# A change to a kernel

A Trainium2 kernel in raw Bass. Each change is traced through the code before it is run; then its result is given, and at the end why.

## The inputs

From the reference program:

~~~python
D_MODEL = 1024
BATCH = 1
SEQ = 256
DEPTH = 2
D_MIX = D_MODEL
W_GROUP = D_MIX // 4
HEAD_DIM = 64
ROT_DIM = HEAD_DIM // 4
ROPE_THETA = 500000.0
Q_BLOCK = 128
EPS = 1e-6
DSA_HEADS = W_GROUP // HEAD_DIM
IDX_HEADS = 8
IDX_DIM = 32
IDX_ROT = IDX_DIM // 4
DSA_TOPK = 256
NSA_HEADS = W_GROUP // HEAD_DIM
CMP_LEN = 32
CMP_STRIDE = 16
SLC_BLOCK = 64
SLC_TOPN = 16
WINDOW = 512
CONV_WIDTH = 3
POOL_GROUPS = 4
POOL_WINDOWS = (2, 4, 8, 16)
POOL_CH = W_GROUP // POOL_GROUPS
D_IN = sum(w for _, w in IN_SPLITS)
take_rows = jax.vmap(lambda a, i: a[i])
GRID_W = 64
CTX_LEN = 256
D_FF = 2816
GLA_HEADS = 4
GLA_DK = 64
GLA_DV = 128
GLA_QK = GLA_HEADS * GLA_DK
GLA_V = GLA_HEADS * GLA_DV
GLA_RANK = 16
GLA_TAU = 16.0
GLA_CHUNK = 64
MLA_HEADS = 4
MLA_D_NOPE = 128
MLA_D_ROPE = 64
MLA_D_V = 128
MLA_D_CQ = 384
MLA_D_CKV = 128
MLA_SCALE = (MLA_D_NOPE + MLA_D_ROPE) ** -0.5
NA_HEADS = 16
NA_HEAD_DIM = 64
NA_KH = 8
NA_KW = 16
ROPE_BASE = 10000.0
N_EVEN = (DEPTH + 1) // 2
def setup_inputs(seed=0):
    out = dict(first_inputs(seed))
    for name, value in second_inputs(seed + 1).items():
        if name != "x":
            out[name + "_2"] = value
    return out
def setup_inputs(seed=0):
    import zlib
    import numpy as np
    out = dict(_drawn_inputs(seed))
    spreads = {}
    factors = {'pe_cmp': 8.0,
     'gla_wg2_b_2': 2.948,
     'gla_norm_g_2': 8.0,
     'mla_q_norm_g_2': 8.0,
     'mla_kv_norm_g_2': 8.0,
     'na_rpb_2': 5.028}
    for name, (base, spread) in spreads.items():
        noise = np.random.default_rng([zlib.crc32(name.encode()), seed]).standard_normal(out[name].shape)
        drawn = base * np.exp(spread * noise) if base else spread * noise
        out[name] = __import__('jax').numpy.asarray(drawn.astype(out[name].dtype))
    for name, factor in factors.items():
        out[name] = (out[name] * factor).astype(out[name].dtype)
    return out
~~~

## The kernel

This version passes the check below. Parts that the changes do not touch are left out, as marked.

~~~python
from contextlib import ExitStack
import numpy as np
import concourse.bass as bass
from concourse import mybir
F32 = mybir.dt.float32
F32R = mybir.dt.float32r
ALU = mybir.AluOpType
ACT = mybir.ActivationFunctionType
AX = mybir.AxisListType.X
P = 128
D = 1024
KT = D // P
T = 256
DEPTH = 2
EPS = 1e-6
HD = 64
DFF = 2816
FH = DFF // P // 2
ALPHA = (2 * DEPTH) ** 0.25
TOPK = T // 4
NCMP = (T - 32) // 16 + 1
GC = 64
MLA_SCALE = 192.0 ** -0.5
# ... lines 24 to 39 left out
    after = {}
    for u in range(-1, 8):
        after[u] = []
# ... lines 43 to 111 left out
C2, C2_N = columns([("ropeM", 2 * T), ("gmask", 2 * P), ("reset", 2 * T)])
# ... lines 113 to 115 left out
class Idx:
# ... lines 117 to 124 left out
    def turn(self):
        return BANKED[self.base] // RING
# ... lines 127 to 137 left out
def build(nc, a):
# ... lines 139 to 144 left out
    with ctx:
# ... lines 146 to 157 left out
        X = fixed("X", [P, KT, 2 * T])
        xh = fixed("xh", [P, KT, 2 * T], F32R)
        xl = fixed("xl", [P, KT, 2 * T], F32R)
# ... lines 161 to 167 left out
        tiny = fixed("tiny", [P, 144])
# ... lines 169 to 171 left out
        ends = {}
        def phase(spec):
            out, o = {}, arena0
            for name, shape, *dt in spec:
                n = (int(np.prod(shape[1:])) * 4 + 31) // 32 * 32
                out[name] = nc.alloc_sbuf_tensor_at(name, shape, dt[0] if dt else F32, offset=o)
                o += n
                ends[name] = o
            assert o <= limit, (spec[0][0], o - limit)
            return out
        def cst(name, tab=None, at=None):
            at, tab = at or CONST, tab or const
            o, n = at[name]
            return tab[:, o:o + n]
        def vcol(name, i, n=1):
            o, _ = VEC[name]
            return vec[:, o + i:o + i + n]
        ident, ones = cst("ident"), cst("ones")
        PS = ctx.enter_context(nc.psum_tensor("PS", [P, 8, 512], F32))
# ... lines 191 to 196 left out
        chunk_used, cond_in, cond_ready = sig("chunk_used"), sig("cond_in"), sig("cond_ready")
# ... lines 198 to 200 left out
        b1 = phase([("CZ", [P, KT, 64]), ("TR", [P, 512]), ("c1", [P, C1_N]), ("MIX", [P, 8, T]), ("SM", [P, 2, 4, T]),
# ... lines 202 to 204 left out
        ff = phase([("HH", [P, FH, 2 * T], F32R), ("HL", [P, FH, 2 * T], F32R), ("SQ", [P, KT, 2 * T]),
                    ("HF", [P, 2, 2 * T]), ("SI", [P, 2, 2 * T]), ("NRM", [P, 4, 2 * T]), ("CBR", [P, 2, D])])
        assert ends["W2"] <= ends["NRM"]
        ev = phase([("c2", [P, C2_N]), ("Q", [P, 2, 2 * T]), ("K", [P, 2, 2 * T]), ("LK", [P, 2, 2 * T]),
# ... lines 209 to 216 stand in the diff
                    ("NV", [P, 4, 1024]), ("NP", [P, 4, 512]), ("NPT", [P, 4, 512])])
        def turns_of(name):
            n = next(r[1] for r in RUNS if r[0] == name)
            turns = (n - (START[name] + n == NSLABS)) // 4
            return turns if turns >= 2 else 0
        def runs_of(eng, name, step):
# ... lines 223 to 242 left out
        def split_hi(act, i, n):
            act.wait_ge(slab_full[i.slot], i.count(16, 16 * (i.turn + 1)))
            if i.base >= FIRST_LEN:
                act.wait_ge(slab_used, i.count(4, i.base - 1))
            act.activation(high(i)[:, 0:n], raw[:, i.slot, 0:n], ACT.Copy).then_inc(hi_done, 1)
        def split_lo(eng, i, n, who="dve"):
            eng.wait_ge(hi_done, i.count(4, HI[i.base] + 1))
            eng.tensor_tensor(low(i)[:, 0:n], raw[:, i.slot, 0:n], high(i)[:, 0:n].bitcast(F32),
                              ALU.subtract).then_inc(lo_done[who], 1)
# ... lines 252 to 270 left out
        def product(pe, out, i, tiles, rows=slice(0, P), ready=None):
            hi, rest_ = high(i), low(i)
# ... lines 273 to 326 left out
            def after(self, ins):
                self.n += 1
                ins.then_inc(self.sem, 1)
                self.eng.wait_ge(self.sem, self.n)
# ... lines 331 to 333 left out
        def inverse_root(ch, dve, out, ins):
            roots["dve"] += 1
            ins.then_inc(on["var_ready"], 1)
            dve.wait_ge(on["root_done"], roots["dve"])
            ch.after(dve.reciprocal(out, out))
        def act_root(act, out):
            roots["act"] += 1
            act.wait_ge(on["var_ready"], roots["act"])
            act.activation(out, out, ACT.Sqrt).then_inc(on["root_done"], 1)
        def bc(ap, n):
            return ap.unsqueeze(1).broadcast_to([ap.shape[0], n, ap.shape[1]])
# ... lines 345 to 353 left out
        ccol = lambda name: cst(name, c1, C1)
        def keys_of(u):
            kind, blk = UNITS[u]
# ... lines 357 to 367 stand in the diff
        ADA = ff["SQ"][:, :, :].rearrange("p (s a) n -> p s (a n)", s=CHUNK_RING)
        CBR = ff["CBR"]
        @block.sync
# ... lines 371 to 410 left out
        c2 = ev["c2"]
        W = ev["W"]
# ... lines 413 to 415 left out
        OA_ = ev["OA"]
        LOGS = (work(G_), OA_[:, 0:2, :])
        SUMS = (work(B_), OA_[:, 2:4, :])
# ... lines 419 to 425 stand in the diff
                s0 = START["eout" if m == 1 else "oout"]
                return [(Idx(s0 + n), slice(2 * n, 2 * n + 2)) for n in range(4)]
            s0 = START["ffo{1}{0}1".format(*FFN_STAGES[m])]
            return [(Idx(s0 + k), slice(k, k + 1)) for k in range(KT)]
        EARLY = {m: 6 if m in (1, 4) else 7 for m in range(6)}
        SQUARES = np.cumsum([0] + [5 if m in (1, 4) else KT for m in range(6)]).tolist()
        def hidden_before(m, half):
            return ([0, 2, 3, 5].index(m) * 2 + half) * FH
# ... lines 434 to 439 left out
        def act_modulate(act, m):
            for k in range(KT):
                act.wait_ge(on["x_chunk"], KT * m + k + 1)
                if k:
                    for cols, scale, shift in modulations(m):
                        mm = act.activation(SQ[:, k, cols], X[:, k, cols], ACT.Identity, bias=shift(k), scale=scale(k))
                    mm.then_inc(on["v_act"], 1)
                    act.wait_ge(on["v_act"], (KT - 1) * m + k)
# ... lines 448 to 453 left out
        def act_scale(act, m):
            act.wait_ge(on["xm_lo"], KT * (m + 1))
            act.activation(X[:, :, 0:WIDTH[m]], X[:, :, 0:WIDTH[m]], ACT.Copy, scale=ALPHA).then_inc(on["x_scaled"], 1)
# ... lines 457 to 550 left out
                dve.tensor_tensor(X[:, k, 0:n], X[:, k, 0:n], PS[:, 4, 0:n], ALU.subtract).then_inc(on["x_centred"], 1)
# ... lines 552 to 556 left out
            dve.tensor_scalar(mu, PS[:, 5, 0:nt], 1.0 / D, None, ALU.mult).then_inc(on["row_ready"], 1)
# ... lines 558 to 561 left out
            dve.tensor_scalar(var, var, 0.0, EPS, ALU.max, ALU.add).then_inc(on["var_ready"], 1)
# ... lines 563 to 638 left out
        def dve_ffn(dve, ch, m):
            l, f, j, n = FFN_STAGES[m]
            for half in range(2):
                h0 = hidden_before(m, half)
                def hidden(i, k):
# ... lines 644 to 657 left out
                    dve.tensor_tensor(hl, hf, hh.bitcast(F32), ALU.subtract).then_inc(on["h_lo"], 1)
# ... lines 659 to 669 left out
                if half and m in CHUNKS_END:
                    dve.wait_ge(chunk_used, CHUNKS_END[m])
                    for g in {0: (1, 2), 2: (3, 4), 3: (5,)}[m]:
                        cols = mod_columns(g)
                        o = VEC["adab"][0] + 24 * g
                        ch.after(dve.tensor_tensor(cols, cols, bl(vec[:, o:o + 24], 2), ALU.add))
# ... lines 676 to 793 stand in the diff
            act_modulate(act, 1)
            s0 = START["even"]
            def act_gate_logs(d):
                act.wait_ge(on["z_in"], d + 1)
                ch.after(act.activation(work(T1), work(T1), ACT.Exp))
                act.activation(work(T1), work(T1), ACT.Ln, bias=1.0).then_inc(on["z_ln"], 1)
            def act_gate_exps(d):
# ... lines 801 to 806 left out
                act.activation(work(QBS[d]), SUMS[d], ACT.Exp).then_inc(on["ge_done"], 1)
                act.activation(work(G_), LOGS[d], ACT.Exp)
                act.activation(tiny[:, o + 32:o + 48], tiny[:, o:o + 16], ACT.Exp).then_inc(on["ge_done"], 1)
# ... lines 810 to 813 left out
            for k in range(9):
# ... lines 815 to 820 left out
                if k == 5:
                    act.wait_ge(drained[1 - i.par], (i.d - 1) // 2 + 1)
                    act.activation(ml["VM"][:, :, :], ev["CQ"][:, :, :], ACT.Square).then_inc(on["cq_sq"], 1)
# ... lines 824 to 834 left out
            act.wait_ge(on["cq_ready"], 1)
            act.activation(CH, ev["CQ"][:, :, :], ACT.Copy).then_inc(on["cq_hi"], 1)
# ... lines 837 to 839 left out
            act.activation(ev["OA"][:, :, :], PS[:, 0:4, :], ACT.Copy).then_inc(on["oa_done"], 1)
            turned_keys(1)
            act.wait_ge(on["oa_done"], 2)
            act.activation(W[:, 0:4, :], ev["OA"][:, :, :], ACT.Square).then_inc(on["gq_sq"], 1)
            for k in range(7):
# ... lines 845 to 854 stand in the diff
            for i, chunks in last_slabs(m):
                dense(pe, i, 2, KT, xh, xl, 0, WIDTH[m], first_done=on["half_out"] if chunks.stop == KT else None)
            pe_sums(pe, m)
        def pe_even(pe):
            s0 = START["even"]
            def gate_inputs(d):
                o, _ = SML["wg2"]
                for ft in range(2):
                    r = slice(32 * d, 32 * d + 16)
                    mm = pe.matmul(PS[:, 4 + ft, :], sml[r, o + ft * P:o + (ft + 1) * P], ev["LK"][r, 0, :], start=True, stop=True)
                mm.then_inc(on["z_out"], 1)
            def turn_keys(d):
                pe.wait_ge(on["kq_ready"], d + 1)
                for ft in range(2):
                    for tt in range(4):
                        mm = pe.transpose(PS[:, 4 + ft, tt * P:(tt + 1) * P], W[:, 2 * G_ + ft, tt * P:(tt + 1) * P], ident)
                mm.then_inc(on["kd_t"], 1)
            for k in range(9):
                i = Idx(s0 + k)
                if k in (5, 6):
                    token_major(pe, i, 4, 256, xh, xl, KT)
                elif k == 0:
                    dense_pair(pe, i, 2 * T, KT)
                elif k > 1:
                    dense(pe, i, 2, KT, xh, xl, 0, 2 * T)
# ... lines 880 to 885 stand in the diff
                    pe.wait_ge(on["cq_sq"], 1)
                    for t in range(4):
                        for c in range(4):
                            at = t + 4 * (c // 3)
                            mm = pe.matmul(PS[:, 6, at:at + 1], ml["VM"][:, c, t * P:(t + 1) * P], ones[:, 0:1],
                                           start=c % 3 == 0, stop=c >= 2)
                    mm.then_inc(on["cq_sum"], 1)
                if k == 6:
                    pe.wait_ge(on["cq_rstd"], 1)
# ... lines 895 to 898 left out
                    mm.then_inc(on["cq_rows"], 1)
# ... lines 900 to 903 left out
            for d in range(2):
# ... lines 905 to 908 left out
                pe.wait_ge(on["qk_ready"], d + 1)
# ... lines 910 to 915 left out
                if d == 0:
                    pe.wait_ge(on["cq_ready"], 1)
                for c in ORDER[d][:7]:
                    cp, tt = c % 2, c // 2
                    rows = slice(cp * HD, cp * HD + HD)
# ... lines 921 to 933 left out
                pe.wait_ge(on["qb_ready"], d + 1)
# ... lines 935 to 942 left out
            pe.wait_ge(on["cq_lo"], 1)
            for k in range(3):
                dense(pe, Idx(START["uq"] + k), 2, 3, CH, CL, 0, 2 * T)
                if k == 0:
                    pe.wait_ge(on["gq_sq"], 1)
# ... lines 948 to 950 left out
                    mm.then_inc(on["gq_sum"], 1)
                if k == 2:
                    pe.wait_ge(on["gq_rstd"], 1)
                    for h in range(4):
                        for t in range(4):
                            o = 104 + 4 * h + t
                            mm = pe.matmul(PS[:, 4 + h, t * P:(t + 1) * P], tiny[:, o:o + 1].broadcast_to([P, P]), ident, start=True, stop=True)
                    mm.then_inc(on["gq_rows"], 1)
            for k in range(4):
                i = Idx(START["ukv"] + k)
                if k < 2:
                    slab_begin(pe, i)
                    for c in range(2):
                        mm = product(pe, PS[:, 2 * i.par + c, :], i, [(c * P, CH[:, 3, :], CL[:, 3, :])])
# ... lines 965 to 980 stand in the diff
            S, OA, CQ = ev["S"], ev["OA"], ev["CQ"]
            chunks = lambda t: t.rearrange("p f (c t) -> p (f c) t", t=GC)
            def gate_input(d):
                dve.wait_ge(on["z_out"], d + 1)
                for ft in range(2):
                    mm = dve.tensor_scalar(LOGS[d][:, ft, :], PS[:, 4 + ft, :], vcol("bg", 2 * d + ft), None, ALU.add)
# ... lines 987 to 992 left out
            def gate_sums(d):
# ... lines 994 to 1011 left out
                dve.tensor_tensor(g, bl(tot, GC), b, ALU.subtract).then_inc(on["ge_in"], 1)
                dve.wait_ge(on["ge_in"], 2 * d + 2)
            def gate_products(d):
                dve.wait_ge(on["ge_done"], 2 * d + 2)
                dve.tensor_tensor(work(G_), work(G_), ev["K"][:, :, :], ALU.mult).then_inc(on["kq_ready"], 1)
                dve.tensor_tensor(work(QE), work(QE), ev["Q"][:, :, :], ALU.mult)
                dve.tensor_tensor(work(KE), work(KE), ev["K"][:, :, :], ALU.mult).then_inc(on["qk_ready"], 1)
                dve.tensor_tensor(work(QBS[d]), work(QBS[d]), ev["Q"][:, :, :], ALU.mult).then_inc(on["qb_ready"], 1)
            for k in range(9):
                i = Idx(s0 + k)
                dve_ahead(dve, i)
                if k < 7:
# ... lines 1024 to 1026 left out
                    elif k in (1, 2):
                        mm = dve.tensor_copy(ev["K" if k == 1 else "LK"][:, :, :], banks(i, 2 * T))
                    elif k in (5, 6):
                        mm = dve.tensor_copy(ev["V"][:, :, 256 * (k - 5):256 * (k - 4)],
                                             banks(i, 512).rearrange("p a (b n) -> p (a b) n", b=2))
                    else:
                        mm = dve.tensor_copy(CQ[:, 2 * (k - 3):2 * (k - 3) + 2, :], banks(i, 2 * T))
                    mm.then_inc(drained[i.par], 1)
                if k == 3:
                    gate_input(0)
# ... lines 1037 to 1042 stand in the diff
                    dve.tensor_scalar(tiny[:, 108:112], PS[:, 6, 4:8], 1.0 / P, EPS, ALU.mult, ALU.add).then_inc(on["var_ready"], 1)
                    roots["dve"] += 1
                    gate_products(0)
                    dve.wait_ge(on["root_done"], roots["dve"])
                    dve.reciprocal(tiny[:, 104:112], tiny[:, 104:112]).then_inc(on["cq_rstd"], 1)
                if k == 6:
                    gate_input(1)
                if k == 7:
                    dve.wait_ge(on["cq_rows"], 1)
# ... lines 1052 to 1055 left out
                    mm.then_inc(on["cq_ready"], 1)
                    gate_sums(1)
            for d in range(2):
# ... lines 1059 to 1064 left out
                for n, c in enumerate(ORDER[d][:7]):
                    cp, tt = c % 2, c // 2
# ... lines 1067 to 1079 left out
                if d == 0:
                    gate_products(1)
                    dve.wait_ge(on["cq_hi"], 1)
                    dve.tensor_tensor(CL, CQ[:, :, :], CH.bitcast(F32), ALU.subtract).then_inc(on["cq_lo"], 1)
            dve.wait_ge(on["og_out"], 2)
            dve.tensor_tensor(OA[:, :, :], OA[:, :, :], PS[:, 0:4, :], ALU.add).then_inc(on["oa_done"], 1)
            dve.wait_ge(on["oa_done"], 2)
            QN, VM = ml["QN"], ml["VM"]
            for k in range(7):
# ... lines 1089 to 1094 left out
                    mm = dve.tensor_copy(ml["QR"][:, :, :], banks(i, 2 * T))
                elif k < 5:
                    mm = dve.tensor_copy(ml["KN"][:, 2 * (k - 3):2 * (k - 3) + 2, :], banks(i, 2 * T))
                else:
                    mm = dve.tensor_copy(VM[:, :, 256 * (k - 5):256 * (k - 4)],
                                         banks(i, 512).rearrange("p a (b n) -> p (a b) n", b=2))
                mm.then_inc(drained[i.par], 1)
                if k == 0:
                    dve.wait_ge(on["gq_sum"], 1)
                    dve.tensor_scalar(tiny[:, 104:120], PS[:, 4, 0:16], 1.0 / P, EPS, ALU.mult, ALU.add).then_inc(on["var_ready"], 1)
                    roots["dve"] += 1
                if k == 1:
                    dve.wait_ge(on["root_done"], roots["dve"])
# ... lines 1108 to 1131 stand in the diff
                act_ahead(act, i)
                act_squares(act, m, i, chunks)
            act_end(act, m)
        def dve_out(dve, ch, m, l, name):
            dve.wait_ge(on["x_scaled"], m + 1)
            for k in range(4):
                i = Idx(START[name] + k)
                dve_ahead(dve, i)
                for c in range(2):
                    if k == 3 and c == 0:
                        dve.wait_ge(on["half_out"], 1 if m == 1 else 2)
# ... lines 1143 to 1145 left out
                    if k == 3 and c == 0:
                        mm.then_inc(on["x6_ready"], 1)
# ... lines 1148 to 1150 left out
        def pe_pairs(pe):
            def scores(w):
                hp, blk = w // 2, w % 2
                if w >= 2:
                    pe.wait_ge(on["n_exp"], 2 * w - 2)
                for e in range(2):
                    r = slice(e * HD, e * HD + HD)
                    pe.matmul(PS[:, 2 * (w % 2) + e, :], od["NQ"][r, hp, blk * P:(blk + 1) * P], od["NK"][r, hp, :],
                              start=True, stop=True).then_inc(on["n_max"], 1)
            def turn(w):
                for e in range(2):
                    pe.wait_ge(on["n_norm"], 2 * w + e + 1)
                    if w:
                        pe.wait_ge(on["n_copy"], 2 * w + e - 1)
                    for kt in range(4):
                        mm = pe.transpose(PS[:, 4 + e, kt * P:(kt + 1) * P], od["NP"][:, 2 * (w % 2) + e, kt * P:(kt + 1) * P], ident)
                    mm.then_inc(on["n_tr"], 1)
            def output(w):
                hp, blk = w // 2, w % 2
                pe.wait_ge(on["n_copy"], 2 * w + 2)
                if hp >= 2 and blk == 0:
                    pe.wait_ge(on["n_lo"], hp - 1)
                for kt in range(4):
                    for e in range(2):
                        mm = pe.matmul(PS[e * HD:e * HD + HD, 6 + hp % 2, blk * P:(blk + 1) * P],
                                       od["NV"][:, kt, (2 * hp + e) * HD:(2 * hp + e + 1) * HD],
                                       od["NPT"][:, 2 * (w % 2) + e, kt * P:(kt + 1) * P], start=kt == 0, stop=kt == 3)
                mm.then_inc(on["n_pv"], 1)
# ... lines 1179 to 1187 left out
        def act_pairs(act):
            def exp(v):
                act.wait_ge(on["n_soft"], v + 1)
                if v >= 4:
                    act.wait_ge(on["n_tr"], v - 3)
                act.activation(od["NP"][:, v % 4, :], PS[:, v % 4, :], ACT.Exp, bias=tiny[:, v % 4:v % 4 + 1],
                               accum_out=tiny[:, 4 + v % 4:5 + v % 4]).then_inc(on["n_exp"], 1)
            def copy(v):
                act.wait_ge(on["n_tr"], v + 1)
                if v >= 4:
                    act.wait_ge(on["n_pv"], v // 2 - 1)
                act.activation(od["NPT"][:, v % 4, :], PS[:, 4 + v % 2, :], ACT.Copy).then_inc(on["n_copy"], 1)
            def hi(hp):
                act.wait_ge(on["n_pv"], 2 * hp + 2)
                act.activation(xh[:, hp, 0:T], PS[:, 6 + hp % 2, 0:T], ACT.Copy).then_inc(on["n_hi"], 1)
# ... lines 1203 to 1214 left out
        def dve_pairs(dve, ch):
            def maxima(v):
                w, e = v // 2, v % 2
                h, blk = 2 * (w // 2) + e, w % 2
                dve.wait_ge(on["n_max"], v + 1)
                o = PS[:, v % 4, 0:T].rearrange("p (r c) -> p r c", c=64)
                ch.after(dve.tensor_tensor(o, o, od["RPB"][:, h, 3 - 2 * blk:7 - 2 * blk, :], ALU.add))
                dve.tensor_reduce(tiny[:, v % 4:v % 4 + 1], PS[:, v % 4, :], AX, ALU.max, negate=True).then_inc(on["n_soft"], 1)
            def normal(v):
                dve.wait_ge(on["n_exp"], v + 1)
                r = tiny[:, 8 + v % 4:9 + v % 4]
                ch.after(dve.reciprocal(r, tiny[:, 4 + v % 4:5 + v % 4]))
                p = od["NP"][:, v % 4, :]
                dve.tensor_scalar(p, p, r, None, ALU.mult).then_inc(on["n_norm"], 1)
            def lo(hp):
                dve.wait_ge(on["n_hi"], hp + 1)
                dve.tensor_tensor(xl[:, hp, 0:T], PS[:, 6 + hp % 2, 0:T], xh[:, hp, 0:T].bitcast(F32), ALU.subtract)\
                    .then_inc(on["n_lo"], 1)
# ... lines 1233 to 1296 left out
        def _(pool):
# ... lines 1298 to 1307 left out
            for l in range(DEPTH):
# ... lines 1309 to 1330 left out
                lo, hi = slice(0, HD), slice(HD, P)
# ... lines 1332 to 1340 left out
                pool.tensor_tensor(W2[:, :, 16:], pm[:, :, :], DU[:, :, 16:], ALU.subtract).then_inc(on["pool_in"], 1)
# ... lines 1342 to 1347 left out
        def _(act):
# ... lines 1349 to 1354 left out
            def softmax_exp(l, u):
                n = keys_of(u)
                act.wait_ge(on["soft_max"], l * UN + u + 1)
                for g in range(4):
                    m = act.activation(b1["SM"][:, u % 2, g, 0:n], b1["SM"][:, u % 2, g, 0:n], ACT.Exp,
                                       bias=tiny[:, 8 * (u % 2) + g:8 * (u % 2) + g + 1],
                                       accum_out=tiny[:, 16 + 8 * (u % 2) + g:17 + 8 * (u % 2) + g])
                m.then_inc(on["exp_done"], 1)
            def block1(l):
# ... lines 1364 to 1438 left out
                for k in range(4):
                    i = Idx(s0 + PLAN.index(("out", k)))
                    act_ahead(act, i)
                    if l == DEPTH - 1 and k < 3:
# ... lines 1443 to 1445 left out
                        for c in CTX_PARTS[k]:
                            m = act.activation(xh[:, c, T:2 * T], X[:, c, T:2 * T], ACT.Identity, bias=mod[:, 0, 0, c, 1:2],
                                               scale=mod[:, 0, 1, c, 1:2])
# ... lines 1449 to 1477 left out
        def _(pe):
# ... lines 1479 to 1487 left out
            def scores(l, u):
                kind, blk = UNITS[u]
                if u >= 2:
                    pe.wait_ge(on["soft_max"], l * UN + u - 1)
                q = {"A": 0}.get(kind, 3)
                for g in range(4):
                    h = (g % 2) * 2 + g // 2
                    r = slice((h % 2) * HD, (h % 2) * HD + HD)
                    lhs = b1["QK"][r, q + h // 2, blk * P:(blk + 1) * P]
                    if kind == "C":
                        rhs = b1["KC"][r, 0, 0:NCMP]
                    else:
                        rhs = b1["QK"][r, {"A": 2, "S": 5, "W": 6}[kind], 0:keys_of(u)]
                    o = (h // 2) * T
                    m = pe.matmul(PS[:, 2 + (u % 2) * 2 + h % 2, o:o + keys_of(u)], lhs, rhs, start=True, stop=True)
                m.then_inc(on["scores_out"], 1)
# ... lines 1504 to 1613 left out
        def _(dve):
# ... lines 1615 to 1619 left out
            def soft1(l, u):
# ... lines 1621 to 1623 left out
                if kind == "A":
                    bias = b1["AB"][:, 0:P] if blk == 0 else b1["AB"][:, P:]
                elif kind == "C":
                    bias = ccol("cmpm")[:, 16 * blk:16 * blk + NCMP]
                else:
                    bias = ccol("tri")[:, P:2 * P] if blk == 0 else ccol("tri")
# ... lines 1630 to 1634 left out
                nm = tiny[:, 8 * (u % 2):8 * (u % 2) + 4]
                ch.after(dve.tensor_reduce(nm, s, AX, ALU.max, negate=True))
                dve.tensor_scalar(nm, nm, FLOOR, None, ALU.min).then_inc(on["soft_max"], 1)
# ... lines 1638 to 1648 left out
                dve.tensor_tensor(s, s, bl(r, n), ALU.mult).then_inc(on["p_ready"], 1)
# ... lines 1650 to 1684 left out
            def rope(l, j):
                t, nch, tab = ((b1["QI"], 3, "ropeI"), (b1["QK"], 7, "ropeA"))[j]
                dve.wait_ge(on["perms_done"], 3 * l + j + 1)
                cs = ccol(tab)
# ... lines 1689 to 1695 left out
            def rope_compressed(l):
                dve.wait_ge(on["perms_done"], 3 * l + 3)
                cs = ccol("ropeC")
# ... lines 1699 to 1705 left out
            def block1(l):
# ... lines 1707 to 1840 left out
                for k in range(4):
                    i = Idx(s0 + PLAN.index(("out", k)))
                    dve_ahead(dve, i)
                    if l == DEPTH - 1 and k < 3:
                        part = CTX_PARTS[k]
                        both = slice(part[0], part[-1] + 1)
# ... lines 1847 to 1864 left out
            dve_modulate(dve, 0, lambda k: dve.scalar_tensor_tensor(out=X[:, k, 0:T], in0=X[:, k, 0:T], scalar=vcol("fnorm", k),
                                                                    in1=tiny3[:, :], op0=ALU.mult, op1=ALU.mult))
# ... lines 1867 to 1885 left out
def rope_tables(pos_angles, head, rot, interleaved=False):
# ... lines 1887 to 1889 left out
    for p in range(P):
# ... lines 1891 to 1895 left out
        else:
            half = rot // 2
# ... lines 1898 to 1900 left out
def constants():
# ... lines 1902 to 1922 left out
    c2 = np.concatenate([cm, sm, same & (q[:, None] <= q[None, :]), same & (q[:, None] > q[None, :]), reset], 1)
# ... lines 1924 to 1929 left out
def pack(x, norm_w, w_in, w_out, conv_w, pe_cmp, w_cmp_k, w_cmp_v, pool_w, pool_scale, final_norm_w,
# ... lines 1931 to 1958 left out
    for l in range(DEPTH):
        for f, wi, wo in ((1, ffn1_w_in_2[l], ffn1_w_out_2[l]), (2, ffn2_w_in_2[l], ffn2_w_out_2[l])):
            for half in range(2):
                ms = range(half * FH, half * FH + FH)
                out[f"ffi{f}{l}{half}"] = np.stack([slab(wi, chunk(cols, m), chunk(cols, m) + DFF) for m in ms])
                rows = wo[half * FH * P:(half + 1) * FH * P]
# ... lines 1965 to 2013 left out
~~~

## The check

Each version is built for the chip and then run in the instruction-level simulator with its race detector on. The run must end, and the outputs must be finite and agree with the reference within bounds. A version can fail by a data race, a semaphore race, a deadlock, NaN or inf, wrong values, a read of memory that it has not written, or a refusal by the build. The simulator fills memory that was never written with NaN and refuses most reads of bytes that still belong to an earlier tile.

## Change 1, to the kernel above

~~~diff
--- before.py
+++ after.py
@@ -209,8 +209,8 @@
                     ("V", [P, 4, 512]), ("CQ", [P, 4, 2 * T]), ("RS", [P, 4, 2 * T]),
                     ("W", [P, 12, 2 * T]), ("KDT", [P, 2, 4, P]), ("S", [P, 8, 2, P]),
                     ("OA", [P, 4, 2 * T])])
-        ml = phase([("c2_", [P, C2_N]), ("PR", [P, 2, 512]), ("K_", [P, 2, 2 * T]), ("LK_", [P, 2, 2 * T]),
-                    ("PTM", [P, 2, 512]), ("V_", [P, 2, 512]), ("CQ_", [P, 4, 2 * T]),
+        ml = phase([("c2_", [P, C2_N]), ("PR", [P, 4, 512]), ("LK_", [P, 2, 2 * T]),
+                    ("PTM", [P, 4, 512]), ("CQ_", [P, 4, 2 * T]),
                     ("RS_", [P, 4, 2 * T]), ("SQ_", [P, 4, 2 * T]), ("QN", [P, 4, 2 * T]),
                     ("QR", [P, 2, 2 * T]), ("KN", [P, 4, 2 * T]), ("VM", [P, 4, 512])])
         od = phase([("nmask", [P, 64]), ("RPB", [P, 16, 7, 64]), ("NQ", [P, 8, T]), ("NK", [P, 8, 2 * T]),
@@ -357,11 +357,10 @@
             return NCMP if kind == "C" else P * (blk + 1)
         names = """xl_written mix_rest x_chunk v_done cz_zero tr_ready mod_cols late_in ctx_in kc_raw conv_done
                     sq_ready rms_in rms_out xm_written perms_done roped blk_ready idx_scores_out idx_relu idx_used scores_out
-                    soft_max exp_done p_ready pt_ready pt_copied pv_done o_taken pool_in pool_out var_ready root_done mixh_done x6_ready half_out x_centred row_ready row_out ln_all ln_sixth v_act cq_rstd cq_rows gq_rstd gq_rows qk_ready qb_ready n_max n_soft n_exp n_norm n_tr n_copy n_pv n_hi n_lo ctx_hi ctx_lo
+                    soft_max exp_done p_ready pt_ready pt_copied pv_done o_taken pool_in pool_out var_ready root_done mixh_done x6_ready half_out x_centred row_ready row_out ln_all ln_sixth v_act cq_rstd cq_rows gq_rstd gq_rows qk_ready qb_ready rk_out gq_read m_max m_soft m_exp m_norm m_tr m_copy m_pv m_hi m_lo n_max n_soft n_exp n_norm n_tr n_copy n_pv n_hi n_lo ctx_hi ctx_lo
                     mixl_done gates_e kc_ready rms_sum sc_ready mod_final xm_hi xm_lo x_scaled gate_act h_hi h_lo ln_sq ln_in
                     ln_sum z_out z_in z_ln ge_in ge_done kq_ready kd_t kdt_done att_out att_masked u_out s_ready og_out oa_done
-                    gq_sum gq_sq mg_hi mg_ready cq_sq cq_sum cq_ready cq_hi cq_lo qk2_ready rm_out c2_in c3_in fmax fsoft fexp
-                    fnorm ftr fcopy fpv fhi flo qkv_ready""".split()
+                    gq_sum gq_sq mg_hi mg_lo mg_ready cq_sq cq_sum cq_ready cq_hi cq_lo qk2_ready rm_out c2_in c3_in qkv_ready""".split()
         on = {n: sig(n) for n in names}
         block = ctx.enter_context(nc.Block())
         STAGE_OF = {base: m for m, steps in CHUNK_STEPS.items() for base, _ in steps}
@@ -419,7 +418,7 @@
         TINY = (0, 48)
         CH, CL = xh[:, 4:8, :], xl[:, 4:8, :]
         ORDER = ([4, 5, 6, 7, 0, 1, 2, 3], [7, 6, 5, 4, 3, 2, 1, 0])
-        MLA_UNITS = [(h, blk, 0) for h in range(4) for blk in range(2)] + [(h, blk, 1) for h in range(4) for blk in range(2)]
+        MLA_PAIRS = [(hp, blk, c) for c in range(2) for hp in range(2) for blk in range(2)]
         NA_PAIRS = 16
         def last_slabs(m):
             if m in (1, 4):
@@ -676,118 +675,123 @@
                         mod_scales(dve, g)
                 steps_of(f"ffo{f}{l}{half}", down)
             post_norm(dve, ch, m)
-        def unit_keys(units, u):
-            return (0, 2 * T) if units[u][2] == 0 else (T, 2 * T)
-        def groups(units, na):
-            step = 4 if na else 2
-            return {g * step + step - 1: g for g in range(len(units) // step)}
-        def pe_attend(pe, units, na, f0, g0, q_ap, k_ap, v_ap, pr, ptm):
-            def score(u):
-                h, blk, ctx_ = units[u]
-                k0, k1 = unit_keys(units, u)
-                if f0 + u >= 2 and u >= 2:
-                    pe.wait_ge(on["fexp"], f0 + u - 1)
-                pairs = q_ap(h, ctx_ * T + blk * P, k0, k1)
-                for n, (q, k) in enumerate(pairs):
-                    mm = pe.matmul(PS[:, u % 2, 0:k1 - k0], q, k, start=n == 0, stop=n == len(pairs) - 1)
-                mm.then_inc(on["fmax"], 1)
-            score(0)
-            score(1)
-            def turn(u):
-                k0, k1 = unit_keys(units, u)
-                pe.wait_ge(on["fnorm"], f0 + u + 1)
-                if u >= 2:
-                    pe.wait_ge(on["fcopy"], f0 + u - 1)
-                for kt in range((k1 - k0) // P):
-                    mm = pe.transpose(PS[:, 2 + u % 2, kt * P:(kt + 1) * P], pr[:, u % 2, kt * P:(kt + 1) * P], ident)
-                mm.then_inc(on["ftr"], 1)
-            def output(u):
-                h, blk, ctx_ = units[u]
-                k0, k1 = unit_keys(units, u)
-                pe.wait_ge(on["fcopy"], f0 + u + 1)
-                g = u // (4 if na else 2)
-                if g >= 2 and u % (4 if na else 2) == 0:
-                    pe.wait_ge(on["flo"], g0 + g - 1)
-                rows = slice((h % 2) * HD, (h % 2) * HD + HD) if na else slice(0, P)
+        def mla_keys(w):
+            return MLA_PAIRS[w][2] * T, 2 * T
+        def pe_mla(pe):
+            def scores(w):
+                hp, blk, c = MLA_PAIRS[w]
+                k0, k1 = mla_keys(w)
+                q = slice(c * T + blk * P, c * T + (blk + 1) * P)
+                if w >= 2:
+                    pe.wait_ge(on["m_exp"], 2 * w - 2)
+                for e in range(2):
+                    pe.matmul(PS[:, 2 * (w % 2) + e, 0:k1 - k0], ml["QN"][:, 2 * hp + e, q], ml["KN"][:, 2 * hp + e, k0:k1], start=True, stop=False)
+                for e in range(2):
+                    r = slice(e * HD, e * HD + HD)
+                    pe.matmul(PS[:, 2 * (w % 2) + e, 0:k1 - k0], ml["QR"][r, hp, q], ev["LK"][r, 1, k0:k1], start=False, stop=True)\
+                        .then_inc(on["m_max"], 1)
+            def turn(w):
+                k0, k1 = mla_keys(w)
+                for e in range(2):
+                    pe.wait_ge(on["m_norm"], 2 * w + e + 1)
+                    if w:
+                        pe.wait_ge(on["m_copy"], 2 * w + e - 1)
+                    for kt in range((k1 - k0) // P):
+                        mm = pe.transpose(PS[:, 4 + e, kt * P:(kt + 1) * P], ml["PR"][:, 2 * (w % 2) + e, kt * P:(kt + 1) * P], ident)
+                    mm.then_inc(on["m_tr"], 1)
+            def output(w):
+                hp, blk, c = MLA_PAIRS[w]
+                k0, k1 = mla_keys(w)
+                g = w // 2
+                pe.wait_ge(on["m_copy"], 2 * w + 2)
+                if g >= 2 and blk == 0:
+                    pe.wait_ge(on["m_lo"], g - 1)
                 nk = (k1 - k0) // P
-                for kt in range(nk):
-                    mm = pe.matmul(PS[rows, 4 + g % 2, blk * P:(blk + 1) * P], v_ap(h, k0 // P + kt),
-                                   ptm[:, u % 2, kt * P:(kt + 1) * P], start=kt == 0, stop=kt == nk - 1)
-                mm.then_inc(on["fpv"], 1)
-            for u in range(len(units)):
-                turn(u)
-                if u + 2 < len(units):
-                    score(u + 2)
-                if u:
-                    output(u - 1)
-            output(len(units) - 1)
-        def act_attend(act, units, na, f0, g0, scale, pr, ptm, chunk0):
-            ends = groups(units, na)
-            def exp(u):
-                k0, k1 = unit_keys(units, u)
-                act.wait_ge(on["fsoft"], f0 + u + 1)
-                if u >= 2:
-                    act.wait_ge(on["ftr"], f0 + u - 1)
-                act.activation(pr[:, u % 2, 0:k1 - k0], PS[:, u % 2, 0:k1 - k0], ACT.Exp, scale=scale,
-                               bias=tiny[:, u % 2:u % 2 + 1], accum_out=tiny[:, 2 + u % 2:3 + u % 2]).then_inc(on["fexp"], 1)
+                for e in range(2):
+                    for kt in range(nk):
+                        mm = pe.matmul(PS[:, 6 + g % 2, e * T + blk * P:e * T + (blk + 1) * P],
+                                       ml["VM"][:, k0 // P + kt, (2 * hp + e) * P:(2 * hp + e + 1) * P],
+                                       ml["PTM"][:, 2 * (w % 2) + e, kt * P:(kt + 1) * P], start=kt == 0, stop=kt == nk - 1)
+                mm.then_inc(on["m_pv"], 1)
+            scores(0)
+            scores(1)
+            for w in range(len(MLA_PAIRS)):
+                turn(w)
+                if w + 2 < len(MLA_PAIRS):
+                    scores(w + 2)
+                if w:
+                    output(w - 1)
+            output(len(MLA_PAIRS) - 1)
+        def act_mla(act):
+            n = len(MLA_PAIRS)
+            def exp(v):
+                k0, k1 = mla_keys(v // 2)
+                act.wait_ge(on["m_soft"], v + 1)
+                if v >= 4:
+                    act.wait_ge(on["m_tr"], v - 3)
+                act.activation(ml["PR"][:, v % 4, 0:k1 - k0], PS[:, v % 4, 0:k1 - k0], ACT.Exp, scale=MLA_SCALE,
+                               bias=tiny[:, v % 4:v % 4 + 1], accum_out=tiny[:, 4 + v % 4:5 + v % 4]).then_inc(on["m_exp"], 1)
+            def copy(v):
+                k0, k1 = mla_keys(v // 2)
+                act.wait_ge(on["m_tr"], v + 1)
+                if v >= 4:
+                    act.wait_ge(on["m_pv"], v // 2 - 1)
+                act.activation(ml["PTM"][:, v % 4, 0:k1 - k0], PS[:, 4 + v % 2, 0:k1 - k0], ACT.Copy).then_inc(on["m_copy"], 1)
             def hi(g):
-                size = 4 if na else 2
-                act.wait_ge(on["fpv"], f0 + (g + 1) * size)
-                ctx_ = units[g * size][2]
-                act.activation(xh[:, chunk0 + g % (8 if na else 4), ctx_ * T:ctx_ * T + T], PS[:, 4 + g % 2, 0:T], ACT.Copy)\
-                    .then_inc(on["fhi"], 1)
+                hp, blk, c = MLA_PAIRS[2 * g]
+                act.wait_ge(on["m_pv"], 2 * g + 2)
+                act.activation(xh[:, 4 + 2 * hp:6 + 2 * hp, c * T:(c + 1) * T], PS[:, 6 + g % 2, :].rearrange("p (e t) -> p e t", e=2),
+                               ACT.Copy).then_inc(on["m_hi"], 1)
             exp(0)
-            for u in range(len(units)):
-                if u + 1 < len(units):
-                    exp(u + 1)
-                k0, k1 = unit_keys(units, u)
-                act.wait_ge(on["ftr"], f0 + u + 1)
-                if u >= 2:
-                    act.wait_ge(on["fpv"], f0 + u - 1)
-                act.activation(ptm[:, u % 2, 0:k1 - k0], PS[:, 2 + u % 2, 0:k1 - k0], ACT.Copy).then_inc(on["fcopy"], 1)
-                if u - 1 in ends:
-                    hi(ends[u - 1])
-            hi(ends[len(units) - 1])
-        def dve_attend(dve, ch, units, na, f0, g0, scale, pr, chunk0):
-            ends = groups(units, na)
-            def maxima(u):
-                h, blk, ctx_ = units[u]
-                k0, k1 = unit_keys(units, u)
-                dve.wait_ge(on["fmax"], f0 + u + 1)
-                s = PS[:, u % 2, 0:k1 - k0]
-                if na:
-                    for half in range(2):
-                        r, rows = 2 * blk + half, slice(half * HD, half * HD + HD)
-                        o = PS[rows, u % 2, 0:T].rearrange("p (r c) -> p r c", c=64)
-                        mm = dve.tensor_tensor(o, o, od["RPB"][rows, h, 3 - r:7 - r, :], ALU.add)
-                    ch.after(mm)
-                nm = tiny[:, u % 2:u % 2 + 1]
-                mm = dve.tensor_reduce(nm, s, AX, ALU.max, negate=True)
-                if scale != 1.0:
-                    ch.after(mm)
-                    mm = dve.tensor_scalar(nm, nm, scale, None, ALU.mult)
-                mm.then_inc(on["fsoft"], 1)
+            exp(1)
+            for w in range(n):
+                for e in range(2):
+                    if w + 1 < n:
+                        exp(2 * w + 2 + e)
+                    copy(2 * w + e)
+                if 2 <= w < 6:
+                    act.wait_ge(on["mg_ready"], w - 1)
+                    act.activation(xh[:, w - 2, :], ev["OA"][:, w - 2, :], ACT.Copy).then_inc(on["mg_hi"], 1)
+                if w and w % 2 == 0:
+                    hi(w // 2 - 1)
+            hi(n // 2 - 1)
+        def dve_mla(dve, ch):
+            n = len(MLA_PAIRS)
+            def maxima(v):
+                k0, k1 = mla_keys(v // 2)
+                dve.wait_ge(on["m_max"], v + 1)
+                nm = tiny[:, v % 4:v % 4 + 1]
+                ch.after(dve.tensor_reduce(nm, PS[:, v % 4, 0:k1 - k0], AX, ALU.max, negate=True))
+                dve.tensor_scalar(nm, nm, MLA_SCALE, None, ALU.mult).then_inc(on["m_soft"], 1)
+            def normal(v):
+                k0, k1 = mla_keys(v // 2)
+                dve.wait_ge(on["m_exp"], v + 1)
+                r = tiny[:, 8 + v % 4:9 + v % 4]
+                ch.after(dve.reciprocal(r, tiny[:, 4 + v % 4:5 + v % 4]))
+                q = ml["PR"][:, v % 4, 0:k1 - k0]
+                dve.tensor_scalar(q, q, r, None, ALU.mult).then_inc(on["m_norm"], 1)
             def lo(g):
-                size = 4 if na else 2
-                dve.wait_ge(on["fhi"], g0 + g + 1)
-                ctx_ = units[g * size][2]
-                c = chunk0 + g % (8 if na else 4)
-                dve.tensor_tensor(xl[:, c, ctx_ * T:ctx_ * T + T], PS[:, 4 + g % 2, 0:T],
-                                  xh[:, c, ctx_ * T:ctx_ * T + T].bitcast(F32), ALU.subtract).then_inc(on["flo"], 1)
+                hp, blk, c = MLA_PAIRS[2 * g]
+                dve.wait_ge(on["m_hi"], g + 1)
+                both, q = slice(4 + 2 * hp, 6 + 2 * hp), slice(c * T, (c + 1) * T)
+                dve.tensor_tensor(xl[:, both, q], PS[:, 6 + g % 2, :].rearrange("p (e t) -> p e t", e=2), xh[:, both, q].bitcast(F32),
+                                  ALU.subtract).then_inc(on["m_lo"], 1)
             maxima(0)
-            for u in range(len(units)):
-                k0, k1 = unit_keys(units, u)
-                dve.wait_ge(on["fexp"], f0 + u + 1)
-                r = tiny[:, 4 + u % 2:5 + u % 2]
-                mm = dve.reciprocal(r, tiny[:, 2 + u % 2:3 + u % 2])
-                ch.after(mm)
-                p = pr[:, u % 2, 0:k1 - k0]
-                dve.tensor_scalar(p, p, r, None, ALU.mult).then_inc(on["fnorm"], 1)
-                if u + 1 < len(units):
-                    maxima(u + 1)
-                if u - 2 in ends:
-                    lo(ends[u - 2])
-            lo(ends[len(units) - 1])
+            maxima(1)
+            for w in range(n):
+                for e in range(2):
+                    normal(2 * w + e)
+                    if w + 1 < n:
+                        maxima(2 * w + 2 + e)
+                if w < 4:
+                    dve.tensor_tensor(ev["OA"][:, w, :], ev["OA"][:, w, :], ev["RS"][:, w, :], ALU.mult).then_inc(on["mg_ready"], 1)
+                else:
+                    dve.wait_ge(on["mg_hi"], w - 3)
+                    dve.tensor_tensor(xl[:, w - 4, :], ev["OA"][:, w - 4, :], xh[:, w - 4, :].bitcast(F32), ALU.subtract)\
+                        .then_inc(on["mg_lo"], 1)
+                if w >= 3 and w % 2:
+                    lo((w - 3) // 2)
+            lo(n // 2 - 1)
         def act_even(act, ch):
             act.wait_ge(on["x_chunk"], KT + 1)
             act.dma_start(c2[:, :], a["c2"]).then_inc(on["c2_in"], 16)
@@ -845,10 +849,8 @@
                 act_ahead(act, Idx(START["uq"] + k))
                 if k == 1:
                     act_root(act, tiny[:, 104:120])
-                if k == 5:
-                    act.wait_ge(on["mg_ready"], 1)
-                    act.activation(xh[:, 0:4, :], ev["OA"][:, :, :], ACT.Copy).then_inc(on["mg_hi"], 1)
-            act_attend(act, MLA_UNITS, False, 0, 0, MLA_SCALE, ml["PR"], ml["PTM"], 4)
+            act_mla(act)
+            act.wait_ge(on["mg_lo"], 4)
             act.dma_start(CBR[:, :, :], a["cond"].rearrange("p (b n) -> p b n", b=2)).then_inc(cond_in, 16)
             act_out(act, 1)
         def pe_out(pe, m):
@@ -880,6 +882,7 @@
                 if k == 3:
                     pe.wait_ge(drained[1 - i.par], (i.d - 1) // 2 + 1)
                     gate_inputs(0)
+                    pe.matmul(PS[:, 7, 0:T], cst("permM"), ev["LK"][:, 1, 0:T], start=True, stop=True).then_inc(on["rk_out"], 1)
                 if k == 5:
                     pe.wait_ge(on["z_in"], 1)
                     gate_inputs(1)
@@ -965,16 +968,14 @@
                     mm.then_inc(slab_used, 1)
                 else:
                     token_major(pe, i, 4, 256, CH, CL, 1, krow=3)
+                if k == 1:
+                    pe.wait_ge(on["gq_read"], 1)
+                    pe.matmul(PS[:, 4, :], cst("permM"), ml["QR"][:, :, 0:T], start=True, stop=True).then_inc(on["rm_out"], 1)
             last_pair(pe, Idx(START["ukv"] + 3))
-            pe.wait_ge(on["mg_ready"], 1)
-            pe.matmul(PS[:, 4, :], cst("permM"), ml["QR"][:, :, 0:T], start=True, stop=True)
-            pe.matmul(PS[:, 5, 0:T], cst("permM"), ev["LK"][:, 1, 0:T], start=True, stop=True).then_inc(on["rm_out"], 1)
             pe.wait_ge(on["qk2_ready"], 1)
-            def qk(h, q0, k0, k1):
-                r = slice((h % 2) * HD, (h % 2) * HD + HD)
-                return [(ml["QN"][:, h, q0:q0 + P], ml["KN"][:, h, k0:k1]), (ml["QR"][r, h // 2, q0:q0 + P], ev["LK"][r, 1, k0:k1])]
-            pe_attend(pe, MLA_UNITS, False, 0, 0, qk, None, lambda h, tt: ml["VM"][:, tt, h * P:(h + 1) * P], ml["PR"], ml["PTM"])
-            pe.wait_ge(on["flo"], 8)
+            pe_mla(pe)
+            pe.wait_ge(on["m_lo"], 4)
+            pe.wait_ge(on["mg_lo"], 4)
             pe_out(pe, 1)
         def dve_even(dve, ch):
             s0 = START["even"]
@@ -1037,6 +1038,12 @@
                 if k == 4:
                     dve.wait_ge(on["c2_in"], 16)
                     gate_sums(0)
+                    dve.wait_ge(on["rk_out"], 1)
+                    rk = OA_[:, 0, 0:T]
+                    dve.tensor_tensor(rk, PS[:, 7, 0:T], cst("ropeM", c2, C2)[:, T:2 * T], ALU.mult)
+                    lk = ev["LK"][:, 1, 0:T]
+                    ch.after(dve.tensor_tensor(lk, lk, cst("ropeM", c2, C2)[:, 0:T], ALU.mult))
+                    ch.after(dve.tensor_tensor(lk, lk, rk, ALU.add))
                 if k == 5:
                     dve.wait_ge(on["cq_sum"], 1)
                     ch.after(dve.tensor_scalar(tiny[:, 104:108], PS[:, 6, 0:4], 1.0 / 384, EPS, ALU.mult, ALU.add))
@@ -1108,24 +1115,17 @@
                     dve.reciprocal(tiny[:, 104:120], tiny[:, 104:120]).then_inc(on["gq_rstd"], 1)
                 if k == 3:
                     dve.wait_ge(on["gq_rows"], 1)
-                    ch.after(dve.scalar_tensor_tensor(out=OA[:, :, :], in0=OA[:, :, :], scalar=vcol("gnorm", 0), in1=PS[:, 4:8, :],
-                                                      op0=ALU.mult, op1=ALU.mult))
-                if k == 4:
-                    dve.tensor_tensor(OA[:, :, :], OA[:, :, :], ev["RS"][:, :, :], ALU.mult).then_inc(on["mg_ready"], 1)
-            dve.wait_ge(on["mg_hi"], 1)
-            ch.after(dve.tensor_tensor(xl[:, 0:4, :], OA[:, :, :], xh[:, 0:4, :].bitcast(F32), ALU.subtract))
-            dve.wait_ge(on["rm_out"], 1)
-            cs = cst("ropeM", c2, C2)
-            CT, ST = cs[:, 0:T], cs[:, T:2 * T]
-            LK, PR, QR = ev["LK"], ml["PR"], ml["QR"]
-            rq, rk = PR[:, 0, :].rearrange("p (c t) -> p c t", c=2), PR[:, 1, 0:T]
-            dve.tensor_tensor(rq, PS[:, 4, :].rearrange("p (c t) -> p c t", c=2), bc(ST, 2), ALU.mult)
-            dve.tensor_tensor(rk, PS[:, 5, 0:T], ST, ALU.mult)
-            dve.tensor_tensor(QR[:, :, 0:T], QR[:, :, 0:T], bc(CT, 2), ALU.mult)
-            ch.after(dve.tensor_tensor(LK[:, 1, 0:T], LK[:, 1, 0:T], CT, ALU.mult))
-            dve.tensor_tensor(QR[:, :, 0:T], QR[:, :, 0:T], rq, ALU.add)
-            dve.tensor_tensor(LK[:, 1, 0:T], LK[:, 1, 0:T], rk, ALU.add).then_inc(on["qk2_ready"], 1)
-            dve_attend(dve, ch, MLA_UNITS, False, 0, 0, MLA_SCALE, ml["PR"], 4)
+                    dve.scalar_tensor_tensor(out=OA[:, :, :], in0=OA[:, :, :], scalar=vcol("gnorm", 0), in1=PS[:, 4:8, :],
+                                             op0=ALU.mult, op1=ALU.mult).then_inc(on["gq_read"], 1)
+                if k == 5:
+                    dve.wait_ge(on["rm_out"], 1)
+                    cs, QR = cst("ropeM", c2, C2), ml["QR"]
+                    rq = ml["PR"][:, 0, :].rearrange("p (c t) -> p c t", c=2)
+                    dve.tensor_tensor(rq, PS[:, 4, :].rearrange("p (c t) -> p c t", c=2), bc(cs[:, T:2 * T], 2), ALU.mult)
+                    ch.after(dve.tensor_tensor(QR[:, :, 0:T], QR[:, :, 0:T], bc(cs[:, 0:T], 2), ALU.mult))
+                    dve.tensor_tensor(QR[:, :, 0:T], QR[:, :, 0:T], rq, ALU.add).then_inc(on["qk2_ready"], 1)
+            dve.wait_ge(on["gq_read"], 1)
+            dve_mla(dve, ch)
             dve_out(dve, ch, 1, 0, "eout")
         def act_out(act, m):
             for i, chunks in last_slabs(m):
~~~

### Trace

1. The hunks, in order.
- `ml`: `PR` and `PTM` grow to [P,4,512]; `K_` and `V_` go.
- `names`: nine `f*` semaphores go; nine `m_*`, `rk_out`, `gq_read` and `mg_lo` come.
- `MLA_UNITS` (16 single-head units) becomes `MLA_PAIRS` (8 head pairs).
- `pe_attend`/`act_attend`/`dve_attend` become `pe_mla`/`act_mla`/`dve_mla`: scores in banks 0-3, transposes in 4-5, outputs in 6-7, tiny columns 0-11.
- `act_even`: the merged `mg_hi` copy moves into `act_mla`; a wait on `mg_lo` 4 precedes the `CBR` DMA.
- `pe_even`: key-rotation matmul into bank 7 at k == 3; query rotation into bank 4 after ukv slab 1; the end waits become `m_lo` 4 and `mg_lo` 4.
- `dve_even`: key rope at k == 4 with `OA_[:, 0, 0:T]` as scratch; `gq_read`; query rope at k == 5; the OA*RS product moves into `dve_mla`.

2. Layout, in units of 2048 bytes after c2 (1280 columns, 2.5 units). In `ev`: Q 0-2, K 2-4, LK 4-6, V 6-10, CQ 10-14, RS 14-18, W 18-30, KDT 30-32, S 32-36, OA 36-40. In the new `ml`: PR 0-4, LK_ 4-6, PTM 6-10, CQ_ 10-14, RS_ 14-18, SQ_ 18-22, QN 22-26, QR 26-28, KN 28-32, VM 32-36. LK and RS stay put; every later offset is unchanged. PR now covers Q and K, and PTM covers all of V. Printed readers of K and Q are `gate_products` on DVE, finished in the d == 0 trip; V is a PE operand of the recurrence, and the first PTM write waits for `m_tr`, a later PE instruction. The Trainium skill's TensorE page says matmuls start and complete in program order, so that closes.

3. Key rope. PE at k == 3 waits for the drain of slab 2, which is `LK`, then issues `pe.matmul(PS[:, 7, 0:T], cst("permM"), ev["LK"][:, 1, 0:T]...)`. DVE at k == 4 has waited `c2_in` 16, then `rk_out` 1. Could PE overwrite bank 7 first? k == 4 is a slab (banks 0-3), k == 5 uses 4, 5 and 6; at k == 6 PE waits `cq_rstd`, which DVE raises at k == 5 after the rope. Gate inputs read LK chunk 0, the rope writes chunk 1. Only main tokens 0:T are rotated, as before.

4. Is the scratch `OA_[:, 0, 0:T]` free? It is LOGS[1], first filled by `gate_input(1)` on DVE at k == 6. The older owner is `CBR` (ff units 38-42, absolute; OA is 38.5-42.5). In FFN stage 0 DVE passed `dve.wait_ge(chunk_used, CHUNKS_END[m])`, so its chunks are consumed. The three DVE ops: rk write, then `ch.after` on lk, then `ch.after` on the add; the wait on the middle op's completion also covers rk on this strict FIFO engine. Closed.

5. Query rope. DVE k == 3 (ukv 0) waits `gq_rows`, reads banks 4:8, raises `gq_read`. PE after ukv 1 waits `gq_read` 1 and writes bank 4 from QR, drained by DVE at k == 2. DVE at k == 5 waits `rm_out`, writes rq to PR[:,0], scales QR, adds, raises `qk2_ready`. There is one PSUM input per op. PE reaches `rm_out` before ukv 2, so DVE's wait at k == 5 can be met.

6. Does `qk2_ready` still cover the slab banks? It now comes at DVE trip k == 5, while ukv 3 is drained at k == 6. `scores(0)` writes banks 0-1 and `scores(1)` banks 2-3, neither with a wait of its own. What stands between is `last_pair(pe, Idx(START["ukv"] + 3))`, called after the loop has already computed all four slabs, with the last slab's Idx. Its body is in a left-out range. Since no product is left to issue, its name and argument fit a wait on the drains of the last two slabs; if it does not wait for ukv 3's drain, this is a race. No printed line shows either, so this stays as the open risk.

7. Scores. Pair w uses banks 2*(w%2)+e, which equals v%4 for v = 2w+e. Both starting matmuls go to different banks, then the K=64 ones with stop, and `m_max` counts v+1 in order. `scores(2)` waits `m_exp` 2, both exps of pair 0; `scores(7)` waits 12, exps 0-11. DVE maxima precede the exps through `m_soft`.

8. Transposes and copies. `turn(1)`, e=1 waits `m_norm` 4 and `m_copy` 2: bank 5 was read by copy(1). `exp(4)` waits `m_tr` 1 for PR slot 0; `copy(4)` waits `m_pv` 1 for PTM slot 0, `copy(15)` waits `m_pv` 6, covering pair 5. These match v-4's uses. For context, k0=256 and k1=512, so two tiles are transposed, copied and read, with VM tiles 2-3.

9. Outputs. Bank 6+g%2 holds e*256+blk*128, 512 columns. Does a `start` spoil another group? Each (e, blk) group finishes its kt loop before the next starts. The skill's PSUM page says `first_mm` clears bits, not data, so finished columns stay. Output 4 (g=2) waits `m_lo` 1, output 6 waits 2. `hi(g)` waits `m_pv` 2g+2, `lo(g)` waits `m_hi` g+1. Destinations xh/xl chunks 4-7 were CH/CL, whose last reader (ukv) precedes on PE.

10. Cycle hunt. ACT w=0: exp(2), copy(0), exp(3), copy(1); scores(2) then needs `m_exp` 2, scores(3) `m_exp` 4. ACT w=2: copy(4) needs output(0), issued after turn(1). hi(0) needs output(1), which follows turn(2) and scores(4) (`m_exp` 6, exp(5) from ACT w=1). DVE w=3: lo(0) needs `m_hi` 1. DVE w=5: lo(1) needs hi(1) at ACT w=4, which needs `m_pv` 4 = output(3) after scores(6) (`m_exp` 10, ACT w=3). DVE w=7: lo(2) needs hi(2) at ACT w=6, `m_pv` 6 = output(5), after turn(6). Last: hi(3), lo(3). All met.

11. Gated mix. DVE w=0..3 raises `mg_ready`; ACT w=2..5 waits 1..4 and writes xh 0-3; DVE w=4..7 waits `mg_hi` 1..4 and writes xl 0-3. `dve.wait_ge(on["gq_read"], 1)` orders OA's norm before OA*RS. PE waits both `m_lo` 4 and `mg_lo` 4 before `pe_out`.

12. Tiny: maxima(v) rewrites column v%4 only after scores(w) waited for exp(v-4); exp(v) rewrites 4+v%4 after `m_soft` v+1, raised behind normal(v-4). Softmax is exp(s*x - s*max), normalised before the transpose, as required.

13. The `CBR` DMA covers OA and the tail of VM (34.5-38.5 against 38-42). ACT has passed hi(3), hence `m_pv` 8, and `mg_lo` 4. Both are free. Semaphores grow by three net, to roughly 120 in this list. Printed uses of the removed `f*` names are all removed too.

14. Every printed count closes. The riskiest new access is `scores(0)`/`scores(1)` over the slab banks after an earlier `qk2_ready`; `last_pair` is what must close it, and its position and argument point to that. The forecast is a pass, with a data race on banks 0-3 as the main alternative.

Verdict before the run: it passes the check (chance of passing: 77 in 100).

### Result

The version passed the check. It also gave the right result on a Trainium2 chip.

## Why change 1 passed

A near version failed with a data race:

~~~text
RaceCondition: Single-core race (core 0)
WRITE(CBR_93) without proper synchronization with prior op READ(OA_104) which is DVE instruction #975, but this WRITE is only synchronized with DVE instructions through #974. The current op is SDMA packets on HWDGE queue of Activation (qActDynamicHW) engines 0,1,2,3,4,5,6,7,8,9,10,11,12,13,14,15 (#8 on engine 0).
Prior Instruction I-16192 : DVE TensorTensor wait:S[mg_hi]>=4 out=[dt.float32r@xl_54_set+1536:[[4096, 128], [1, 512]]] in=[dt.float32@OA_104_set+1536:[[2048, 128], [1, 512]], dt.float32@xh_53_set+1536:[[4096, 128], [1, 512]]] op=AluOpType.subtract  update:S[mg_lo]++1
[cut]
~~~

From that version to this one:

~~~diff
--- before.py
+++ after.py
@@ -851,4 +851,5 @@
                     act_root(act, tiny[:, 104:120])
             act_mla(act)
+            act.wait_ge(on["mg_lo"], 4)
             act.dma_start(CBR[:, :, :], a["cond"].rearrange("p (b n) -> p b n", b=2)).then_inc(cond_in, 16)
             act_out(act, 1)
~~~

The easiest place to break is the `CBR` reload after the attention. `CBR` and `OA` share bytes: in 2048-byte units from the arena start, `CBR` is 38 to 42 and `OA` is 38.5 to 42.5. The change moves the low half of the gated mix into `dve_mla`, where DVE at w = 4 to 7 reads `OA` and raises `mg_lo`.

ACT's last waits in `act_mla` do not cover the final read. `hi(3)` waits `m_pv` 8, which follows DVE's `normal(15)`. The `OA` chunk 3 subtract comes after `normal(15)` in DVE's order. Only `act.wait_ge(on["mg_lo"], 4)` before `act.dma_start(CBR[:, :, :], ...)` orders it.

The near version lacks that line. Its message names the pair: a write of `CBR_93` on the Activation queue against DVE #975, a read of `OA_104_set+1536` (chunk 3) waiting `mg_hi` >= 4 and raising `mg_lo`. It was ordered only through #974, likely `normal(15)`.

The rule, from the message and the code: a DMA that overwrites shared bytes must be ordered after their last reader.

The trace in hindsight. The forecast was right. Step 13 decided it: it placed `CBR` at 38-42 over OA (its "covers" is loose, as OA runs half a unit past `CBR`), and named both `hi(3)` with `m_pv` 8 and `mg_lo` 4 as what ACT has passed. Step 11 had already listed the DVE writes of xl at w = 4 to 7, without saying that they read OA and raise `mg_lo`. Step 14 ranked another place as riskiest, the score banks after the earlier `qk2_ready`, rather than the line the near version lacked. Step 6 rested on left-out lines and a guess from a name; the run, with no race reported, settles that doubt for this version. Step 4's claim that the `CBR` chunks were consumed also rests on left-out counts; no race was reported there.

To carry over. When a change moves the last read of a buffer into a later loop, check that a later DMA into overlapping bytes is ordered after that read, for example by that read's own semaphore, not just after an earlier product of the same loop.
